# Two conditioned layers: S5 scan, sparse attention, gated feed-forward

A Trainium2 kernel in raw Bass, and a series of changes to it. Each change is traced through the code, then its result is given.

The kernel runs two layers whose matrix products stream weights through a four-slot ring: the sync engine loads, the scalar and vector engines split each weight into high and low parts, and the tensor engine multiplies. At the start, four column blocks of `ada_w` pass through the four slots of `col_raw[0]`; `by_pe` names the units that the tensor engine adds directly into `M[:, 0]`, and the vector engine sums the others into `col_acc`, which `col_sums` then adds. A slot is refilled only after `col_used` or `col_summed` shows that its previous unit was read, and `col_landed` has one semaphore per slot. Later chunks of `ada_w` are summed between weight units and stored in `grow` or `modcol`. Many dependent vector instructions are ordered by `link`, which raises `dve` and waits for a running count; within the runs, `chain_at` sets the start of that count from the entries of `links`.

## The inputs

The reference program's inputs, by name, type and shape:

~~~text
x: float32 [1, 256, 2048]
c: float32 [1, 2048]
positions: int32 [1, 256]
ada_w: float32 [2, 2048, 12288]
ada_b: float32 [2, 12288]
ln_g: float32 [2, 2, 2048]
ln_b: float32 [2, 2, 2048]
s5_in_w: float32 [1, 2048, 2048]
s5_a_re: float32 [1, 128, 64]
s5_a_im: float32 [1, 128, 64]
s5_log_dt: float32 [1, 128]
s5_b_re: float32 [1, 128, 64, 16]
s5_b_im: float32 [1, 128, 64, 16]
s5_c_re: float32 [1, 128, 16, 64]
s5_c_im: float32 [1, 128, 16, 64]
s5_d: float32 [1, 2048]
s5_glu_w: float32 [1, 2048, 4096]
s5_glu_b: float32 [1, 4096]
dsa_in_w: float32 [1, 2048, 7248]
dsa_out_w: float32 [1, 2048, 2048]
ffn_w_in: float32 [2, 2048, 11264]
ffn_w_out: float32 [2, 5632, 2048]
~~~

## The kernel

This version passes the check below. Parts that the changes do not touch are left out, as marked.

~~~python
from contextlib import ExitStack
import numpy as np
import concourse.bass as bass
from concourse import mybir
F32 = mybir.dt.float32
F32R = mybir.dt.float32r
I32 = mybir.dt.int32
ALU = mybir.AluOpType
ACT = mybir.ActivationFunctionType
AXX = mybir.AxisListType.X
ds = bass.ds
P = 128
SEQ = 256
TOK = SEQ // P
D = 2048
KT = D // P
DEPTH = 2
HEADS = 16
HD = D // HEADS
IDX_HEADS = 16
IDX_DIM = 64
TOPK = min(256, SEQ // 4)
D_FF = 5632
GROUPS = 128
GSIZE = 16
STATE = 64
ALPHA = (2.0 * DEPTH) ** 0.25
LN_EPS = 1e-5
ROPE_THETA = 10000.0
NB = 512
UK = 2
RING = 4
CW = 1024
STAGE = 2 * D // CW
COLS = 2 * STAGE
AW = 512
AU = D // P
LAPS = AU // RING
SHARED = 2
COL_PE = SHARED * LAPS
COL_DVE = STAGE * AU - COL_PE
ARING = 8
G = D // AW
STREAM = [(0, 0, 2 * D, 0, None), (G, 0, 5 * D, 1, None), (2 * G, 1, 2 * D, 0, None),
          (3 * G, 1, 0, None, 4 * KT), (5 * G, 1, 3 * D, None, 6 * KT), (7 * G, 1, 5 * D, 1, None)]
STREAMED = 8 * G
TC = 64
PAIRS = GROUPS // 2
TWO_PI = 6.283185307179586
C1 = 6.28125
C2 = float(np.float32(int((TWO_PI - C1) * 2 ** 21) / 2 ** 21))
C3 = float(np.float32(TWO_PI - C1 - C2))
ROUND = 12582912.0
MASKED = -3.0e38
TAKEN = -3.3e38
UNSEEN = 1.0e30
def shape_constants():
    out = np.zeros((P, 98), np.float32)
# ... lines 59 to 63 left out
    out[:, 97] = odd
    return out
def build(nc, x, c, positions, ada_w, ada_b, ln_g, ln_b, s5_in_w, s5_a_re, s5_a_im, s5_log_dt, s5_b_re, s5_b_im,
          s5_c_re, s5_c_im, s5_d, s5_glu_w, s5_glu_b, dsa_in_w, dsa_out_w, ffn_w_in, ffn_w_out, consts, out):
    ctx = ExitStack()
    with ctx:
        K = 1024
        MAP = {}
        top = [0]
        def region(name, size):
            MAP[name] = top[0]
            top[0] += size
# ... lines 76 to 82 left out
        ctx.enter_context(nc.sbuf_tensor("slab", [P, top[0] // 4], F32))
        def at(name, where, shape, dtype=F32, plus=0):
            return nc.alloc_sbuf_tensor_at(name, shape, dtype, offset=base + MAP[where] + plus)
        xz = at("xz", "xz", [P, TOK, D])
        hT_hi = at("hT_hi", "hT_hi", [P, KT, SEQ], F32R)
# ... lines 88 to 92 left out
        w_lo = at("w_lo", "w_lo", [P, RING, UK, NB], F32R)
        grow = at("grow", "growA", [P, 2 * D])
        ada_raw = at("ada_raw", "ada_raw", [P, ARING, AW])
        ada_acc = at("ada_acc", "ada_acc", [P, AW])
# ... lines 97 to 101 left out
        glub = at("glub", "lnrow", [P, 2, NB])
        stg = [at("stgA", "stgA", [P, TOK, NB]), at("stgB", "stgB", [P, TOK, NB])]
        ident = at("ident", "ident", [P, P])
        ones = at("ones", "ones", [P, P])
# ... lines 106 to 182 left out
        PS = [ctx.enter_context(nc.psum_tensor("psA", [P, TOK, NB], F32)),
              ctx.enter_context(nc.psum_tensor("psB", [P, TOK, NB], F32))]
        T = ctx.enter_context(nc.psum_tensor("psT", [P, 2, NB], F32))
        M = ctx.enter_context(nc.psum_tensor("psM", [P, 2, NB], F32))
        def sem(name):
            return ctx.enter_context(nc.semaphore(name))
# ... lines 189 to 216 left out
        class Run:
            def __init__(self, kind, n, w, col, row=0, units=KT // UK, layer=0, part=0, ada=(), before=None):
                self.kind, self.n, self.w, self.row, self.units = kind, n, w, row, units
                self.col = col
# ... lines 221 to 227 left out
        glu = Run("glu", 4, s5_glu_w[0], (D, 0), ada=[(0, 2, 2), (2, 4, 4)], before="s5")
        runs = [s5_in, glu]
        parts = [4, 4, 3]
        for layer in range(DEPTH):
            if layer == 1:
                runs += [Run("rope", 4, dsa_in_w[0], (0, NB), layer=1, ada=[(0, 4, 21)], before="ln"),
                         Run("v", 2, dsa_in_w[0], (2 * D, 2 * D + NB), layer=1, ada=[(0, 2, 25)]),
                         Run("idx", 1, dsa_in_w[0], (3 * D, 3 * D + NB), layer=1, ada=[(0, 1, 27)]),
                         Run("ki", 1, dsa_in_w[0], (3 * D + IDX_HEADS * IDX_DIM, 0), layer=1),
                         Run("z", 2, dsa_out_w[0], (0, NB), layer=1, part=2, before="attention")]
            done = 0
            for part, n in enumerate(parts):
                ada = [[[(0, 2, 6), (2, 4, 8)], [(0, 4, 12)], [(0, 2, 18), (2, 3, 20)]], [[(0, 4, 28)], [], []]][layer][part]
                z_ada = [[[(0, 2, 10)], [(0, 2, 16)], []], [[], [], []]][layer][part]
                runs += [Run("ff", n, ffn_w_in[layer], (done * NB, D_FF + done * NB), layer=layer, part=part, ada=ada,
                             before="ln" if part == 0 else None),
                         Run("z", 2, ffn_w_out[layer], (0, NB), row=done * NB, units=2 * n, layer=layer, part=part,
                             ada=z_ada)]
                done += n
        attn_out_chunks = 7 * G
        assert SEQ // TC == STAGE
        attn_out = next(r for r in runs if r.before == "attention")
        unit = turn = hs = aT_parts = norms = 0
        roped = 1
        use = [0, 0]
        for r in runs:
# ... lines 254 to 261 left out
            unit += r.per * r.n
            r.turns = {"u": 2, "rope": 2, "idx": 2, "ff": 1, "ki": 1}.get(r.kind, 0)
            turn += r.turns * r.n
            use[0] += r.n
            use[1] += r.n if r.blocks == 2 else 0
            roped += r.n * r.blocks if r.kind in ("rope", "idx", "ki") else 0
            aT_parts += r.n if r.kind == "ff" else 0
        runs[-1].final = True
        UNITS, TURNS, NORMS = unit, turn, norms
        AHEAD = RING - 1
        def iterations(eng, r):
            cuts = sorted({0, 1, r.n} | {a for a, b, q in r.ada} | {b for a, b, q in r.ada})
            for lo, hi in zip(cuts[:-1], cuts[1:]):
                q = next((q + lo - a for a, b, q in r.ada if a <= lo < b), None)
                if hi - lo == 1 or r is runs[0] or r is runs[-1]:
                    for i in range(lo, hi):
                        yield i, (None if q is None else q + i - lo), q
                else:
                    with eng.Fori(lo, hi) as i:
                        yield i, (None if q is None else i + (q - lo)), q
        def streamed(q_first):
            return next(e for e in reversed(STREAM) if e[0] <= q_first)
        def not_gates(q_first):
            return sum(streamed(q)[3] is None for q in range(q_first))
        def ada_at(n, per):
            return [k for k in range(AU) if 1 + k * (per - 5) // AU == n]
        def column_source(m):
            return m // (2 * STAGE), m // STAGE % 2 * 3 * D - m // STAGE * STAGE * CW
        def by_pe(m, k):
            return m < SHARED and k % RING == RING - 1
        def col_before(m, k):
            pe_units = sum(by_pe(n // AU, n % AU) for n in range(m * AU + k))
            return pe_units, m * AU + k - pe_units
        def closing(r, i):
            if not (isinstance(i, int) and i == 0):
                return r, i - 1
            before = runs.index(r) - 1
            return None if r.before or before < 0 else (runs[before], runs[before].n - 1)
        def closes(r):
            return r is runs[-1] or bool(runs[runs.index(r) + 1].before)
        def product(r, i, s):
            return r.unit + i * r.per + (s + 1) * r.units
        def cols(i, s):
            return ds(i * (2 * NB) + s * NB, NB)
        block = ctx.enter_context(nc.Block())
        @block.sync
        def _(sp):
            sp.dma_start(cst[:], consts).then_inc(in_landed, 16)
# ... lines 310 to 320 left out
            sp.dma_start(pos_i[:], positions.rearrange("b (a p) -> p (b a)", p=P), allow_slow_non_contiguous=True).then_inc(in_landed, 16)
            def column(first, i, step):
                at_ = first + i * step
                return at_ if isinstance(at_, int) else sp.snap(at_)
            def ada_unit(first, k, layer, col):
                if not (isinstance(first, int) and first + k < ARING):
                    sp.wait_ge(ada_used, first + (k - ARING + 1))
                sp.dma_start(ada_raw[:, k % ARING], ada_w[layer, k * P:(k + 1) * P, ds(col, AW)]
                             ).then_inc(ada_landed[k % ARING], 16)
            def col_unit(ring, k, layer, col):
                sp.dma_start(col_raw[ring][:, k % RING], ada_w[layer, k * P:(k + 1) * P, ds(col, CW)]
                             ).then_inc(col_landed[k % RING], 16)
            def first_col_unit(m, k):
                if m * AU + k >= RING:
                    last = divmod(m * AU + k - RING, AU)
                    if by_pe(*last):
                        sp.wait_ge(col_used, col_before(*last)[0] + 1)
                    else:
                        sp.wait_ge(col_summed, col_before(*last)[1] + 1)
                col_unit(0, k, 0, m * CW)
            def w_unit(r, n, s, k, col):
                row = r.row + k * UK * P
                sp.dma_start(w_raw[:, n % RING, :, 0:r.width],
                             r.w[row:row + UK * P, ds(col, r.width)].rearrange("(k p) n -> p k n", p=P)
                             ).then_inc(w_landed[n % RING], 16)
            for k in range(AU):
                first_col_unit(0, k)
                if k == 3:
# ... lines 349 to 361 left out
            for r in runs:
                if r is runs[0]:
                    sp.wait_ge(col_used, COL_PE)
                    sp.wait_ge(col_summed, COL_DVE)
                if r is glu:
                    sp.wait_ge(w_lo_ready, glu.unit)
                    layer, c0 = column_source(STAGE)
                    with sp.Fori(STAGE, 2 * STAGE) as m:
# ... lines 370 to 373 left out
                for i, q, q_first in iterations(sp, r):
# ... lines 375 to 380 left out
                    for n in range(r.per):
# ... lines 382 to 384 left out
                        if first and r is glu:
                            sp.wait_ge(col_used, COL_PE + STAGE * AU + (n - RING + 1))
                        elif not (first and r is runs[0]) and not (r is glu and n == r.units):
                            sp.wait_ge(w_lo_ready, u + (n - RING + 1 + early))
# ... lines 389 to 401 left out
        def _(pool):
# ... lines 403 to 428 left out
            for r in runs:
                if r.before == "ln":
                    if r.norm == 0:
                        pool.wait_ge(ps_free[1], glu.use[1] + glu.n)
                    if r.norm == 2:
                        pool.wait_ge(idx_full, TOK * IDX_HEADS)
# ... lines 435 to 446 left out
                if r is s5_in:
                    pool.wait_ge(col_added, STAGE)
                for i, q, q_first in iterations(pool, r):
                    if r.kind == "glu":
                        pool.wait_ge(ps_free[1], r.use[1] + i)
                        for which, c0 in ((0, D), (1, 0)):
                            pool.dma_start(glub[:, which], s5_glu_b[0:1, ds(i * NB + c0, NB)].to_broadcast([P, NB])).then_inc(glub_landed, 16)
                    if q is not None:
                        load_brow(q, q_first)
# ... lines 456 to 458 left out
        def _(act):
# ... lines 460 to 496 left out
            def std(norm):
                act.wait_ge(var_ready, norm + 1)
                nc.scalar.activation(rstd[:, :, 1], rstd[:, :, 0], ACT.Sqrt).then_inc(std_ready, 1)
# ... lines 500 to 506 left out
            def s5():
# ... lines 508 to 521 left out
                for ch in range(SEQ // TC):
                    b = ch % 2
                    if ch == 0:
                        act.wait_ge(w_used, glu.unit)
                        act.wait_ge(chunk_stored, 2)
                    if ch >= 2:
# ... lines 528 to 535 left out
                    if ch >= 1:
                        gelu(ch - 1)
                act.wait_ge(col_used, COL_PE + STAGE * AU)
                act.wait_ge(y_full, SEQ // TC - 1)
                for c in range(STAGE):
# ... lines 541 to 551 left out
            def attention():
                n = 0
                for t in range(TOK):
                    for h in range(IDX_HEADS):
                        act.wait_ge(idx_full, n + 1)
                        if n >= 2:
                            act.wait_ge(idx_read, n - 1)
                        else:
                            act.wait_ge(w_used, attn_out.unit)
                        nc.scalar.activation(relu[:, n % 2, 0:(t + 1) * P], PS[h % 2][:, h // 2 % 2, 0:(t + 1) * P],
                                             ACT.Relu, scale=IDX_DIM ** -0.5).then_inc(idx_relu, 1)
                        n += 1
                for a in range(TOK * HEADS + 2):
                    if a < TOK * HEADS:
                        N = (a // HEADS + 1) * P
                        act.wait_ge(lg_ready, a + 1)
                        if a >= 2:
                            act.wait_ge(pT_full, a - 1)
                        nc.scalar.activation(prob[:, a % 2, 0:N], logit[:, a % 2, 0:N], ACT.Exp, bias=soft[:, a % 4, 1:2],
                                             accum_out=soft[:, a % 4, 2:3]).then_inc(exp_done, 1)
                    if 1 <= a <= TOK * HEADS:
                        b = a - 1
                        N = (b // HEADS + 1) * P
                        act.wait_ge(pT_full, b + 1)
                        nc.scalar.activation(probT[:, b % 2, 0:N], T[:, b % 2, 0:N], ACT.Copy).then_inc(pT_ready, 1)
                    if a >= 5 and a % 4 == 1:
                        g = a // 4 - 1
                        t, h = divmod(4 * g, HEADS)
                        act.wait_ge(o_full, g + 1)
                        nc.scalar.activation(hT_hi[:, h:h + 4, t * P:(t + 1) * P],
                                             M[:, g % 2].rearrange("p (h t) -> p h t", t=P), ACT.Copy).then_inc(o_hi, 1)
            def finish(r, i, s):
                if r.kind in ("u", "v") or (r.kind == "ff" and s == 0):
                    act.wait_ge(w_used, product(r, i, s))
                if r.kind == "u":
                    nc.scalar.activation(stg[s][:], PS[s][:], ACT.Copy).then_inc(ps_free[s], 1)
                if r.kind == "ff" and s == 0:
                    act.wait_ge(ps_free[1], r.use[1] + i)
                    nc.scalar.activation(stg[0][:], PS[0][:], ACT.Silu).then_inc(ps_free[0], 1)
                if r.kind == "glu" and s == 0:
                    act.wait_ge(ps_free[0], r.use[0] + i + 1)
                    nc.scalar.activation(stg[0][:], stg[0][:], ACT.Sigmoid).then_inc(sigmoid_done, 1)
                if r.kind == "v":
                    nc.scalar.activation(v[:, :, cols(i, s)], PS[s][:], ACT.Copy).then_inc(ps_free[s], 1)
            def turned(r, i, s):
                if r.kind == "u":
                    read_T(r, i, s, uT[:, ds(i * 8 + s * 4, 4)])
                if r.kind == "rope":
                    read_T(r, i, s, qkT[:, ds(i * 8 + s * 4, 4)])
                if r.kind == "idx":
                    if s == 0:
                        act.wait_ge(row_used, 4 * (NORMS - 1))
                    read_T(r, i, s, qiT[:, 4 * s:4 * s + 4])
                if r.kind == "ff" and s == 1:
                    read_T(r, i, 0, aT_hi[:, ds(i * 4, 4)], hi=True)
                if r.kind == "ki" and s == 0:
                    read_T(r, i, 0, kiT[:])
# ... lines 609 to 644 left out
        def _(vec):
            V = nc.vector
            chain = [0]
            def link(ins):
                chain[0] += 1
                ins.then_inc(dve, 1)
                vec.wait_ge(dve, chain[0])
            def lo_unit(u, n):
                vec.wait_ge(w_hi_ready, u + (n + 1))
                V.tensor_tensor(w_lo[:, n % RING], w_raw[:, n % RING], w_hi[:, n % RING].bitcast(F32), ALU.subtract
                                ).then_inc(w_lo_ready, 1)
            def ada_unit(q, k):
                vec.wait_ge(ada_landed[k % ARING], q * (16 * AU // ARING) + 16 * (k // ARING + 1))
                if k == 0:
                    if not (isinstance(q, int) and q == 0):
                        vec.wait_ge(chunk_summed, q)
                    V.tensor_scalar(ada_acc[:], ada_raw[:, 0], csil[:, 0:1], None, ALU.mult).then_inc(ada_used, 1)
                else:
                    vec.wait_ge(ada_used, q * AU + k)
                    V.scalar_tensor_tensor(out=ada_acc[:], in0=ada_raw[:, k % ARING], scalar=csil[:, k:k + 1],
                                           in1=ada_acc[:], op0=ALU.mult, op1=ALU.add).then_inc(ada_used, 1)
            def store_chunk(q, q_first):
                chunk0, _, _, gate, column = streamed(q_first)
                vec.wait_ge(chunk_summed, q + 1)
                if gate is not None:
                    vec.wait_ge(brow_landed, (q - not_gates(q_first) + 1) * 16)
                    V.scalar_tensor_tensor(out=grow[:, ds((q - chunk0) * AW + gate * D, AW)], in0=M[:, 1], scalar=1.0,
                                           in1=brow[:], op0=ALU.add, op1=ALU.add).then_inc(chunk_stored, 1)
                else:
                    c = ds((q - chunk0) * (AW // P) + column, AW // P)
                    V.tensor_tensor(modcol[:, c], modcol[:, c], M[:, 1, 0:AW // P], ALU.add).then_inc(chunk_stored, 1)
            def col_unit(m, k):
                n = col_before(m, k)[1]
                acc = col_acc[m % 2]
                vec.wait_ge(col_landed[k % RING], (m * LAPS + k // RING + 1) * 16)
                if k == 0:
                    if m >= 2:
                        vec.wait_ge(col_added, m - 1)
                    V.tensor_scalar(acc[:], col_raw[0][:, 0], csil[:, 0:1], None, ALU.mult).then_inc(col_summed, 1)
                else:
                    vec.wait_ge(col_summed, n)
                    V.scalar_tensor_tensor(out=acc[:], in0=col_raw[0][:, k % RING], scalar=csil[:, k:k + 1],
                                           in1=acc[:], op0=ALU.mult, op1=ALU.add).then_inc(col_summed, 1)
            def col_units(m, first, end):
                for k in range(first, end):
                    if not by_pe(m, k):
                        col_unit(m, k)
            def store_columns():
                vec.wait_ge(col_added, STAGE)
                c = slice(0, STAGE * (CW // P))
                link(V.tensor_copy(modcol[:, c], M[:, 0, c]))
# ... lines 696 to 710 left out
            LIM = 3.1415925
# ... lines 712 to 826 left out
            def s5():
# ... lines 828 to 839 left out
                for ch in range(SEQ // TC):
                    b = ch % 2
                    vec.wait_ge(bu_read, KT * (ch + 1))
                    for t in range(TC):
                        for half in range(2):
# ... lines 845 to 847 left out
                            s = carry[:, :, g] if t == 0 else st[b][:, t - 1, :, g]
                            V.tensor_tensor(prod[:, :, :, g], s.unsqueeze(1).to_broadcast([P, 2, 2, 32]), lam4[:, :, :, g],
                                            ALU.mult).then_inc(rec, 1)
                        for half in range(2):
# ... lines 852 to 868 left out
                for s in range(2):
                    c = slice((STAGE + 2 * s) * (CW // P), (STAGE + 2 * s + 2) * (CW // P))
                    part = modcol[:, c].rearrange("p (a b) -> p a b", a=2)
                    ins = V.tensor_tensor(part, part, PS[s][:, :, 0:CW // P], ALU.add)
                link(ins)
                gelu_lo(SEQ // TC - 1)
            def rope(r, i, s, heads, half, table):
# ... lines 876 to 879 left out
                wide = heads * 2 * half
                for t in range(TOK):
                    at0 = t * half + (0 if table == "h" else 2 * (HD // 2))
                    shape = [P, heads, 2, half]
                    cosb, sinb = (w[:, at0:at0 + half].unsqueeze(1).unsqueeze(1).to_broadcast(shape) for w in (cos_t, sin_t))
                    src = PS[s][:, t, c0:c0 + wide].rearrange("p (h x d) -> p h x d", x=2, d=half)
                    dst = stg[s][:, t, 0:wide].rearrange("p (h x d) -> p h x d", x=2, d=half)
                    other = rt[:, 0:wide].rearrange("p (h x d) -> p h x d", x=2, d=half)
                    V.tensor_tensor(dst, src, cosb, ALU.mult)
                    link(V.tensor_tensor(other, src, sinb, ALU.mult))
                    if t == TOK - 1 and r.kind != "ki":
                        vec.sem_inc(ps_free[s], 1)
                    V.tensor_tensor(dst[:, :, 0], dst[:, :, 0], other[:, :, 1], ALU.subtract)
                    ins = V.tensor_tensor(dst[:, :, 1], dst[:, :, 1], other[:, :, 0], ALU.add)
                    if t < TOK - 1:
                        link(ins)
                return ins
            def links(r):
                return {"u": (0, 0), "v": (0, 0), "ff": (0, 0), "z": (2, 2) if r.part == 2 else (1, 1), "glu": (0, 4),
                        "rope": (3, 3), "idx": (3, 3), "ki": (0, 4)}[r.kind]
            def attention():
                vec.wait_ge(constants, 7)
                vec.wait_ge(T_full, attn_out.turn)
                link(V.tensor_scalar(off[:], causal[:], -MASKED, MASKED, ALU.mult, ALU.add))
                n = 0
                for t in range(TOK):
                    N = (t + 1) * P
                    for h in range(IDX_HEADS):
                        vec.wait_ge(idx_relu, n + 1)
                        if h == 0:
                            V.tensor_scalar(score[:, 0, 0:N], relu[:, n % 2, 0:N], wic[:, t, 0:1], None, ALU.mult
                                            ).then_inc(idx_read, 1)
                        else:
                            vec.wait_ge(idx_read, n)
                            V.scalar_tensor_tensor(out=score[:, 0, 0:N], in0=relu[:, n % 2, 0:N], scalar=wic[:, t, h:h + 1],
                                                   in1=score[:, 0, 0:N], op0=ALU.mult, op1=ALU.add).then_inc(idx_read, 1)
                        n += 1
                    vec.wait_ge(idx_read, n)
                    link(V.tensor_tensor(score[:, 1, 0:N], score[:, 0, 0:N], causal[:, t, 0:N], ALU.mult))
                    link(V.tensor_tensor(score[:, 0, 0:N], score[:, 1, 0:N], off[:, t, 0:N], ALU.add))
                    for k in range(TOPK // 8):
                        a, b = k % 2, 1 - k % 2
                        link(V.max(best[:], score[:, a, 0:N]))
                        link(V.match_replace(score[:, b, 0:N], best[:], score[:, a, 0:N], TAKEN))
                    a = TOPK // 8 % 2
                    link(V.tensor_scalar(score[:, 1 - a, 0:N], score[:, a, 0:N], (MASKED + TAKEN) / 2, None, ALU.is_le))
                    link(V.tensor_tensor(score[:, a, 0:N], score[:, 1 - a, 0:N], causal[:, t, 0:N], ALU.mult))
                    link(V.tensor_scalar(selb[:, t, 0:N], score[:, a, 0:N], -1.0, UNSEEN, ALU.add, ALU.mult))
                A = TOK * HEADS
                def o_lo(g):
                    t, h = divmod(4 * g, HEADS)
                    vec.wait_ge(o_hi, g + 1)
                    V.tensor_tensor(hT_lo[:, h:h + 4, t * P:(t + 1) * P], M[:, g % 2].rearrange("p (h t) -> p h t", t=P),
                                    hT_hi[:, h:h + 4, t * P:(t + 1) * P].bitcast(F32), ALU.subtract).then_inc(o_ready, 1)
                for a in range(A + 1):
                    if a < A:
                        t = a // HEADS
                        N = (t + 1) * P
                        vec.wait_ge(lg_full, a + 1)
                        if a >= 2:
                            vec.wait_ge(exp_done, a - 1)
                        link(V.scalar_tensor_tensor(out=logit[:, a % 2, 0:N], in0=PS[a % 2][:, a // 2 % 2, 0:N], scalar=HD ** -0.5,
                                                    in1=selb[:, t, 0:N], op0=ALU.mult, op1=ALU.add))
                        link(V.reduce_max(soft[:, a % 4, 0:1], logit[:, a % 2, 0:N], AXX))
                        V.tensor_scalar(soft[:, a % 4, 1:2], soft[:, a % 4, 0:1], -1.0, None, ALU.mult).then_inc(lg_ready, 1)
                    if a >= 1:
                        b = a - 1
                        N = (b // HEADS + 1) * P
                        vec.wait_ge(exp_done, b + 1)
                        link(V.reciprocal(soft[:, b % 4, 3:4], soft[:, b % 4, 2:3]))
                        V.tensor_scalar(prob[:, b % 2, 0:N], prob[:, b % 2, 0:N], soft[:, b % 4, 3:4], None, ALU.mult
                                        ).then_inc(p_ready, 1)
                    if a % 4 == 3 and a >= 7:
                        o_lo(a // 4 - 1)
                o_lo(A // 4 - 1)
            def chain_at(r, i, s):
                chain[0] = r.chain + i * sum(links(r)) + s * links(r)[0]
            def finish(r, i, s):
                full = r.use[s] + i + 1
                if r.kind == "z":
                    vec.wait_ge(w_used, product(r, i, s))
                    c = cols(i, s)
                    gate = 0 if r is attn_out else D
                    g = grow[:, ds(gate + i * (2 * NB) + s * NB, NB)].unsqueeze(1).to_broadcast([P, TOK, NB])
                    V.tensor_tensor(stg[s][:], PS[s][:], g, ALU.mult).then_inc(ps_free[s], 1)
                    vec.wait_ge(ps_free[s], full)
                    link(V.tensor_tensor(xz[:, :, c], xz[:, :, c], stg[s][:], ALU.add))
                    if r.part == 2:
                        for t in range(TOK):
                            ins = V.bn_stats(stats[:, t, ds(i * 2 + s, 1)].rearrange("p a b -> p (a b)"), xz[:, t, c])
                        link(ins)
                if r.kind == "glu":
                    vec.wait_ge(w_used, product(r, i, s))
                    if s == 0:
                        vec.wait_ge(glub_landed, i * 32 + 32)
                    V.tensor_tensor(stg[s][:], PS[s][:], glub[:, s].unsqueeze(1).to_broadcast([P, TOK, NB]), ALU.add
                                    ).then_inc(ps_free[s], 1)
                if r.kind == "glu" and s == 1:
                    vec.wait_ge(ps_free[1], full)
                    vec.wait_ge(sigmoid_done, i + 1)
                    link(V.tensor_tensor(stg[1][:], stg[0][:], stg[1][:], ALU.mult))
                    c = ds(i * NB, NB)
                    g = grow[:, c].unsqueeze(1).to_broadcast([P, TOK, NB])
                    link(V.tensor_tensor(stg[1][:], stg[1][:], g, ALU.mult))
                    link(V.tensor_tensor(xz[:, :, c], xz[:, :, c], stg[1][:], ALU.add))
                    for t in range(TOK):
                        ins = V.bn_stats(stats[:, t, ds(i, 1)].rearrange("p a b -> p (a b)"), xz[:, t, c])
                    link(ins)
                if r.kind == "ff" and s == 1:
                    vec.wait_ge(ps_free[0], r.use[0] + i + 1)
                    vec.wait_ge(w_used, product(r, i, 1))
                    V.tensor_tensor(stg[1][:], stg[0][:], PS[1][:], ALU.mult).then_inc(ps_free[1], 1)
                if r.kind in ("rope", "idx"):
                    heads, half, table = (4, 64, "h") if r.kind == "rope" else (8, 32, "i")
                    rope(r, i, s, heads, half, table).then_inc(rope_ready, 1)
                if r.kind == "ki":
                    link(rope(r, i, 0, 1, 32, "i"))
                    V.tensor_copy(stg[0][:, :, 64:128], stg[0][:, :, 0:64]).then_inc(rope_ready, 1)
                    V.tensor_scalar(wic[:], PS[0][:, :, 0:IDX_HEADS], IDX_HEADS ** -0.5, None, ALU.mult
                                    ).then_inc(ps_free[0], 1)
            def turned(r, i, s):
                if r.kind == "ff" and s == 1:
                    vec.wait_ge(T_hi, r.aT0 + i + 1)
                    V.tensor_tensor(aT_lo[:, ds(i * 4, 4)].rearrange("p a t -> p (a t)"), T[:].rearrange("p a t -> p (a t)"),
                                    aT_hi[:, ds(i * 4, 4)].rearrange("p a t -> p (a t)").bitcast(F32), ALU.subtract
                                    ).then_inc(T_free, 1)
            for r in runs:
                if r.before == "s5":
                    s5()
                elif r.before == "attention":
                    attention()
                if r is runs[0] or r is glu:
                    for n in range(AHEAD):
                        lo_unit(r.unit, n)
# ... lines 1014 to 1019 left out
                before = runs[runs.index(r) - 1]
                r.chain = chain[0] if r.before else before.chain + before.n * sum(links(before))
                for i, q, q_first in iterations(vec, r):
                    u = r.unit + i * r.per
                    stop = isinstance(i, int) and i == r.n - 1 and (r is runs[0] or r is runs[-1])
                    last = closing(r, i)
                    for n in range(r.per):
                        if n == 0 and last:
                            chain_at(*last, 1)
                            finish(*last, last[0].blocks - 1)
                        if r.blocks == 2 and n == r.units:
                            chain_at(r, i, 0)
                            finish(r, i, 0)
                        if not (stop and n + AHEAD >= r.per):
                            lo_unit(u, n + AHEAD)
                        if r.before == "ln" and isinstance(i, int) and i == 0 and n in (3, 6, 9, 12):
                            affine(r.norm, n // 3 - 1, ALPHA)
                        if q is not None:
                            for kk in ada_at(n, r.per):
                                ada_unit(q, kk)
                            if n == r.per - 1:
                                store_chunk(q, q_first)
                        if n == 3 and last:
                            turned(*last, last[0].blocks - 1)
                if closes(r):
                    chain_at(r, r.n - 1, 1)
                    finish(r, r.n - 1, r.blocks - 1)
                    turned(r, r.n - 1, r.blocks - 1)
            moments(NORMS)
            for chunk in range(4):
                link(normalise(chunk))
                affine(NORMS, chunk, 1.0, last=out_ready)
        @block.tensor
        def _(pe):
            MM = nc.tensor.matmul
            def turn_T(full, wait, src):
                for sem_, value in wait:
                    pe.wait_ge(sem_, value)
                if not (isinstance(full, int) and full == 1):
                    pe.wait_ge(T_free, full - 1)
                for t in range(TOK):
                    for j in range(4):
                        ins = nc.tensor.transpose(T[:, j // 2, (j % 2) * SEQ + t * P:(j % 2) * SEQ + (t + 1) * P],
                                                  src(t, j), ident[:])
                ins.then_inc(T_full, 1)
            def sum_chunk(q, q_first):
                pe.wait_ge(ada_used, (q + 1) * AU)
                if not (isinstance(q, int) and q == 0):
                    pe.wait_ge(chunk_stored, q)
                if streamed(q_first)[3] is not None:
                    ins = MM(M[:, 1], ones[:], ada_acc[:], start=True, stop=True)
                else:
                    for j in range(AW // P):
                        ins = MM(M[:, 1, j:j + 1], ada_acc[:, j * P:(j + 1) * P], ones[:, 0:1], start=True, stop=True)
                ins.then_inc(chunk_summed, 1)
            def col_product(m, j, unit, by, stop):
                return MM(M[:, 0, m * (CW // P) + j:m * (CW // P) + j + 1], unit[:, j * P:(j + 1) * P], by,
                          start=False, stop=stop)
            def col_units(m, first, end):
                for k in range(first + RING - 1, end, RING):
                    pe.wait_ge(col_landed[k % RING], m * (16 * AU // RING) + 16 * (k // RING + 1))
                    for j in range(CW // P):
                        ins = col_product(m, j, col_raw[0][:, k % RING], csil[:, k:k + 1], False)
                    ins.then_inc(col_used, 1)
            def col_sums(m):
                pe.wait_ge(col_summed, col_before(m + 1, 0)[1])
                for j in range(CW // P):
                    ins = col_product(m, j, col_acc[m % 2], ones[:, 0:1], m == STAGE - 1 and j == CW // P - 1)
                ins.then_inc(col_added, 1)
            def col_row_chunk(m):
                row = 32 * (m - STAGE)
                for k in range(AU):
                    pe.wait_ge(col_landed[k % RING], m * (16 * AU // RING) + 16 * (k // RING + 1))
                    for h in range(2):
                        ins = MM(M[row:row + 1, h], csil[:, k:k + 1], col_raw[1][:, k % RING, h * NB:(h + 1) * NB],
                                 start=k == 0, stop=k == AU - 1)
                    ins.then_inc(col_used, 1)
            pe.wait_ge(constants, 2)
            pe.wait_ge(in_landed, 16 * 9)
            nc.tensor.transpose(M[:, 0, 0:2 * KT], cdn[:], ident[0:2 * KT, 0:2 * KT])
            pe.wait_ge(bias_landed, 64)
            nc.tensor.transpose(M[:, 0, 2 * P:3 * P], biasn[:], ident[:])
            nc.tensor.transpose(M[:, 0, P:2 * P], parn[:], ident[:]).then_inc(pe_prep, 1)
            pe.wait_ge(act_prep, 4)
            pe.wait_ge(bias_ready, 1)
            MM(M[:, 0, 0:STAGE * (CW // P)], ident[:], modcol[:, 0:STAGE * (CW // P)], start=True, stop=False)
            col_units(0, 0, AU - RING)
            pe.wait_ge(dve_prep, 3)
            nc.tensor.transpose(M[:, 1, 0:P], lam_twice[0][:].rearrange("p a n -> p (a n)"), ident[:]).then_inc(pe_prep, 1)
            nc.tensor.transpose(M[:, 1, P:2 * P], lam_twice[1][:].rearrange("p a n -> p (a n)"), ident[:]).then_inc(pe_prep, 1)
            for n in range(8):
                if n >= 4:
                    pe.wait_ge(dve_prep, 6 + n - 4)
                ri, p4 = divmod(n, 4)
                for k in range(4):
                    ins = nc.tensor.transpose(PS[n % 2][:, n // 2 % 2, k * P:(k + 1) * P],
                                              Bbar[ri][:, 4 * p4 + k].rearrange("p a n -> p (a n)"), ident[:])
                ins.then_inc(pe_prep, 1)
            col_units(0, AU - RING, AU)
            col_sums(0)
            col_units(1, 0, AU)
            for n in range(16):
                if n < 4:
                    pe.wait_ge(dve_prep, 13)
                else:
                    pe.wait_ge(act_prep, 6 + n - 4)
                ri, j4 = divmod(n % 8, 4)
                for k in range(4):
                    j = 4 * j4 + k
                    src = Bdiag[ri][:, 4 * j:4 * j + 4].rearrange("p g a k -> p (g a k)") if n < 8 else \
                        Cmask[ri][:, j].rearrange("p a n -> p (a n)")
                    ins = nc.tensor.transpose(PS[n % 2][:, n // 2 % 2, k * P:(k + 1) * P], src, ident[:])
                ins.then_inc(pe_prep, 1)
            pe.wait_ge(dve_prep, 5)
            for m in range(1, STAGE):
                col_sums(m)
            def s5():
                for ch in range(SEQ // TC + 1):
# ... lines 1138 to 1150 left out
                    if ch >= 1:
                        if ch == 1:
                            pe.wait_ge(chunk_stored, 2)
                        col_row_chunk(STAGE + ch - 1)
                        b = (ch - 1) % 2
                        pe.wait_ge(states_ready, ch)
# ... lines 1157 to 1165 left out
                pe.wait_ge(rows_read, 1)
                for c in range(STAGE):
                    for j in range(CW // P):
                        ins = MM(PS[c // 2][:, c % 2, j:j + 1], col_row[32 * c:32 * c + 1, j * P:(j + 1) * P],
                                 ones[32 * c:32 * c + 1, 0:1], start=True, stop=True)
                ins.then_inc(rows_turned, 1)
            def attention():
                n = 0
                pe.wait_ge(T_free, attn_out.turn)
                pe.wait_ge(ps_free[0], attn_out.use[0])
                pe.wait_ge(ps_free[1], attn_out.use[1])
                for t in range(TOK):
                    N = (t + 1) * P
                    for h in range(IDX_HEADS):
                        if n >= 4:
                            pe.wait_ge(idx_relu, n - 3)
                        rows = slice(64 * (h % 2), 64 * (h % 2) + 64)
                        MM(PS[h % 2][:, h // 2 % 2, 0:N], qiT[rows, h // 2, t * P:(t + 1) * P], kiT[rows, 0:N],
                           start=True, stop=True).then_inc(idx_full, 1)
                        n += 1
                A = TOK * HEADS
                pe.wait_ge(idx_relu, n)
                pe.wait_ge(chunk_stored, attn_out_chunks)
                def logits(a):
                    t, h = divmod(a, HEADS)
                    N = (t + 1) * P
                    if a >= 4:
                        pe.wait_ge(lg_ready, a - 3)
                    MM(PS[a % 2][:, a // 2 % 2, 0:N], qkT[:, h, t * P:(t + 1) * P], qkT[:, HEADS + h, 0:N],
                       start=True, stop=True).then_inc(lg_full, 1)
                logits(0)
                logits(1)
                for a in range(A + 2):
                    if a + 2 < A:
                        logits(a + 2)
                    if 1 <= a <= A:
                        b = a - 1
                        pe.wait_ge(p_ready, b + 1)
                        if b >= 2:
                            pe.wait_ge(pT_ready, b - 1)
                        for k in range(b // HEADS + 1):
                            ins = nc.tensor.transpose(T[:, b % 2, k * P:(k + 1) * P], prob[:, b % 2, k * P:(k + 1) * P], ident[:])
                        ins.then_inc(pT_full, 1)
                    if a >= 2:
                        b = a - 2
                        t, h = divmod(b, HEADS)
                        pe.wait_ge(pT_ready, b + 1)
                        if b % 4 == 0 and b >= 8:
                            pe.wait_ge(o_ready, b // 4 - 1)
                        for k in range(t + 1):
                            ins = MM(M[:, b // 4 % 2, b % 4 * P:(b % 4 + 1) * P], v[:, k, h * P:(h + 1) * P],
                                     probT[:, b % 2, k * P:(k + 1) * P], start=k == 0, stop=k == t)
                        if b % 4 == 3:
                            ins.then_inc(o_full, 1)
            def turn_x(r, g):
                wait = [(x_landed, 16)] if r.before == "x" else [(xn_ready, 4 * r.norm + g + 1)]
                turn_T(r.hturn + g + 1, wait, lambda t, j: xz[:, t, g * NB + j * P:g * NB + (j + 1) * P])
# ... lines 1223 to 1283 left out
_INS = ["x", "c", "positions", "ada_w", "ada_b", "ln_g", "ln_b", "s5_in_w", "s5_a_re", "s5_a_im", "s5_log_dt", "s5_b_re",
        "s5_b_im", "s5_c_re", "s5_c_im", "s5_d", "s5_glu_w", "s5_glu_b", "dsa_in_w", "dsa_out_w", "ffn_w_in", "ffn_w_out"]
def kernel(**inputs):
# ... lines 1287 to 1290 left out
    for name in _INS:
        a = np.ascontiguousarray(inputs[name])
        arrays[f"in_{name}"] = a
        args.append(nc.dram_tensor(f"in_{name}", a.shape, mybir.dt.from_np(a.dtype), kind="ExternalInput").ap())
    arrays["in_consts"] = shape_constants()
    args.append(nc.dram_tensor("in_consts", (P, 98), F32, kind="ExternalInput").ap())
    args.append(nc.dram_tensor("out", (1, SEQ, D), F32, kind="ExternalOutput").ap())
# ... lines 1298 to 1301 left out
~~~

## The check

Each version is built for the chip and then run in the instruction-level simulator with its race detector on. The run must end, and the outputs must be finite and agree with the reference within bounds. A version can fail by a data race (a PSUM bank conflict among them), a semaphore race, a deadlock, NaN or inf, wrong values, a read of memory that it has not written, or a refusal by the build. The simulator fills memory that was never written with NaN and refuses most reads of bytes that still belong to an earlier tile.

## Change 1, to the kernel above

~~~diff
--- before.py
+++ after.py
@@ -32,12 +32,11 @@
 RING = 4
 CW = 1024
 STAGE = 2 * D // CW
-COLS = 2 * STAGE
 AW = 512
 AU = D // P
 LAPS = AU // RING
-SHARED = 2
-COL_PE = SHARED * LAPS
+PE_SLOTS = [2, 1]
+COL_PE = sum(PE_SLOTS) * LAPS
 COL_DVE = STAGE * AU - COL_PE
 ARING = 8
 G = D // AW
@@ -288,7 +287,7 @@
         def column_source(m):
             return m // (2 * STAGE), m // STAGE % 2 * 3 * D - m // STAGE * STAGE * CW
         def by_pe(m, k):
-            return m < SHARED and k % RING == RING - 1
+            return m < len(PE_SLOTS) and k % (RING // PE_SLOTS[m]) == RING // PE_SLOTS[m] - 1
         def col_before(m, k):
             pe_units = sum(by_pe(n // AU, n % AU) for n in range(m * AU + k))
             return pe_units, m * AU + k - pe_units
@@ -895,7 +894,7 @@
                         link(ins)
                 return ins
             def links(r):
-                return {"u": (0, 0), "v": (0, 0), "ff": (0, 0), "z": (2, 2) if r.part == 2 else (1, 1), "glu": (0, 4),
+                return {"u": (0, 0), "v": (0, 0), "ff": (0, 0), "z": (2, 2) if r.part == 2 else (1, 1), "glu": (1, 3),
                         "rope": (3, 3), "idx": (3, 3), "ki": (0, 4)}[r.kind]
             def attention():
                 vec.wait_ge(constants, 7)
@@ -976,11 +975,8 @@
                                     ).then_inc(ps_free[s], 1)
                 if r.kind == "glu" and s == 1:
                     vec.wait_ge(ps_free[1], full)
-                    vec.wait_ge(sigmoid_done, i + 1)
                     link(V.tensor_tensor(stg[1][:], stg[0][:], stg[1][:], ALU.mult))
                     c = ds(i * NB, NB)
-                    g = grow[:, c].unsqueeze(1).to_broadcast([P, TOK, NB])
-                    link(V.tensor_tensor(stg[1][:], stg[1][:], g, ALU.mult))
                     link(V.tensor_tensor(xz[:, :, c], xz[:, :, c], stg[1][:], ALU.add))
                     for t in range(TOK):
                         ins = V.bn_stats(stats[:, t, ds(i, 1)].rearrange("p a b -> p (a b)"), xz[:, t, c])
@@ -1041,6 +1037,11 @@
                                 store_chunk(q, q_first)
                         if n == 3 and last:
                             turned(*last, last[0].blocks - 1)
+                        if r.kind == "glu" and n == r.units + 2:
+                            vec.wait_ge(sigmoid_done, i + 1)
+                            chain_at(r, i, 0)
+                            g = grow[:, ds(i * NB, NB)].unsqueeze(1).to_broadcast([P, TOK, NB])
+                            link(V.tensor_tensor(stg[0][:], stg[0][:], g, ALU.mult))
                 if closes(r):
                     chain_at(r, r.n - 1, 1)
                     finish(r, r.n - 1, r.blocks - 1)
@@ -1076,7 +1077,7 @@
                 return MM(M[:, 0, m * (CW // P) + j:m * (CW // P) + j + 1], unit[:, j * P:(j + 1) * P], by,
                           start=False, stop=stop)
             def col_units(m, first, end):
-                for k in range(first + RING - 1, end, RING):
+                for k in (k for k in range(first, end) if by_pe(m, k)):
                     pe.wait_ge(col_landed[k % RING], m * (16 * AU // RING) + 16 * (k // RING + 1))
                     for j in range(CW // P):
                         ins = col_product(m, j, col_raw[0][:, k % RING], csil[:, k:k + 1], False)
@@ -1108,6 +1109,8 @@
             nc.tensor.transpose(M[:, 1, 0:P], lam_twice[0][:].rearrange("p a n -> p (a n)"), ident[:]).then_inc(pe_prep, 1)
             nc.tensor.transpose(M[:, 1, P:2 * P], lam_twice[1][:].rearrange("p a n -> p (a n)"), ident[:]).then_inc(pe_prep, 1)
             for n in range(8):
+                if n == 4:
+                    col_units(0, AU - RING, AU)
                 if n >= 4:
                     pe.wait_ge(dve_prep, 6 + n - 4)
                 ri, p4 = divmod(n, 4)
~~~

The change gives the tensor engine column units by `PE_SLOTS`, adds a `col_units` call at `n == 4`, and moves the glu gate multiply onto `stg[0]`. Two things are to be checked: whether every unit selected by `by_pe` enters `M[:, 0]` exactly once with `col_used` counting it once, and whether the `dve` values set by `chain_at` agree with the links issued per glu iteration.

With `PE_SLOTS = [2, 1]`, `by_pe` is true for the eight odd units of block 0. `col_units(0, 0, AU - RING)` takes six, and `col_units(0, AU - RING, AU)` takes 13 and 15. That call stands both at `n == 4` and after the loop, so two units are visited and counted twice.

At `n == 4`, unit 13 brings `col_used` to 7, the count that `first_col_unit` awaits before loading unit 1 of block 1 into slot 1. The vector engine takes that unit as its tenth, and `col_summed` at 10 releases unit 5 of block 1 into slot 1, its sixth load. The repeated call waits for `col_landed[1]` at 64, four loads, and reads slot 1 as unit 13. That read races with the sixth load. The extra terms are the second fault, visible only once outputs are compared.

The glu counts agree: one link in the unit loop from `r.chain` + 4i, three in `finish` from `r.chain` + 4i + 1, as `(1, 3)` says.

Verdict: it fails with a data race.

Result: the version failed with a data race.

~~~text
RaceCondition: Single-core race (core 0)
READ(col_raw0_64) without proper synchronization with prior op WRITE(col_raw0_64) that updates col_landed1 to 96, but this READ only waited on col_landed1 >= 80. The prior op is SDMA packets on HWDGE queue of SP (qSPDynamicHW) engines 0,1,2,3,4,5,6,7,8,9,10,11,12,13,14,15 (#38 on engine 0).
Prior Instruction I-211 :  SP DMACopy wait:S[col_summed]>=10 out=[dt.float32@col_raw0_64_set+1024:[[4096, 128], [1, 1024]]] in=[dt.float32@in_ada_w_set+7865344:[[12288, 128], [1, 1024]]] queue=qSPDynamicHW mode=Copy oob_is_err=True cce_op=AluOpType.bypass single_packet=False ant_dge_precooked=True  update:S[col_landed1]+=16
[cut]
~~~

## Change 2, to the kernel above

This one passes the check and is taken as given; some later changes start from it.

~~~diff
--- before.py
+++ after.py
@@ -895,7 +895,7 @@
                         link(ins)
                 return ins
             def links(r):
-                return {"u": (0, 0), "v": (0, 0), "ff": (0, 0), "z": (2, 2) if r.part == 2 else (1, 1), "glu": (0, 4),
+                return {"u": (0, 0), "v": (0, 0), "ff": (0, 0), "z": (2, 2) if r.part == 2 else (1, 1), "glu": (1, 3),
                         "rope": (3, 3), "idx": (3, 3), "ki": (0, 4)}[r.kind]
             def attention():
                 vec.wait_ge(constants, 7)
@@ -976,11 +976,8 @@
                                     ).then_inc(ps_free[s], 1)
                 if r.kind == "glu" and s == 1:
                     vec.wait_ge(ps_free[1], full)
-                    vec.wait_ge(sigmoid_done, i + 1)
                     link(V.tensor_tensor(stg[1][:], stg[0][:], stg[1][:], ALU.mult))
                     c = ds(i * NB, NB)
-                    g = grow[:, c].unsqueeze(1).to_broadcast([P, TOK, NB])
-                    link(V.tensor_tensor(stg[1][:], stg[1][:], g, ALU.mult))
                     link(V.tensor_tensor(xz[:, :, c], xz[:, :, c], stg[1][:], ALU.add))
                     for t in range(TOK):
                         ins = V.bn_stats(stats[:, t, ds(i, 1)].rearrange("p a b -> p (a b)"), xz[:, t, c])
@@ -1041,6 +1038,11 @@
                                 store_chunk(q, q_first)
                         if n == 3 and last:
                             turned(*last, last[0].blocks - 1)
+                        if r.kind == "glu" and n == r.units + 2:
+                            vec.wait_ge(sigmoid_done, i + 1)
+                            chain_at(r, i, 0)
+                            g = grow[:, ds(i * NB, NB)].unsqueeze(1).to_broadcast([P, TOK, NB])
+                            link(V.tensor_tensor(stg[0][:], stg[0][:], g, ALU.mult))
                 if closes(r):
                     chain_at(r, r.n - 1, 1)
                     finish(r, r.n - 1, r.blocks - 1)
~~~

## Change 3, on top of change 2

~~~diff
--- before.py
+++ after.py
@@ -895,7 +895,7 @@
                         link(ins)
                 return ins
             def links(r):
-                return {"u": (0, 0), "v": (0, 0), "ff": (0, 0), "z": (2, 2) if r.part == 2 else (1, 1), "glu": (1, 3),
+                return {"u": (0, 0), "v": (0, 0), "ff": (0, 0), "z": (2, 2) if r.part == 2 else (1, 1), "glu": (0, 4),
                         "rope": (3, 3), "idx": (3, 3), "ki": (0, 4)}[r.kind]
             def attention():
                 vec.wait_ge(constants, 7)
~~~

The change sets the glu entry of `links` back to `(0, 4)`, leaving the gate multiply on `stg[0]` in the unit loop. Two things are to be checked: whether each `link` in the glu `finish` waits for a `dve` count that includes its own instruction, and whether the sum of the entry equals the links that one glu iteration issues.

In the version it starts from, each glu iteration issues its gate multiply as a link in the unit loop and three more links in `finish`. With `(0, 4)`, `chain_at(r, i, 0)` starts at `r.chain` + 4i, and the gate multiply correctly waits for 4i + 1. `chain_at(r, i, 1)` adds `links(r)[0]`, now 0, so it also starts at 4i.

The product into `stg[1]` is the instruction that raises `dve` to 4i + 2, but its `link` waits for 4i + 1, which the gate multiply has already supplied. The next instruction adds `stg[1]` to `xz` with the product possibly still in the pipe. The Trainium skill's page "VectorE: DVE Perf Modes" states that the drain between vector instructions does not make such a read safe, so `stg[1]` races. The addition's own link is one short as well, which exposes `bn_stats` to `xz`, but that read comes after.

The sum is 0 + 4, and 1 + 3 links are issued, so the starts `r.chain` + 4i of later glu iterations stay right and no wait is unreachable; the fault is the missing order.

Verdict: it fails with a data race.

Result: the version failed with a data race.

~~~text
RaceCondition: Single-core race (core 0)
READ(stgB_69) without proper synchronization with prior op WRITE(stgB_69) which is DVE instruction #1799, but this READ is only synchronized with DVE instructions through #1798.
Prior Instruction I-10561 : DVE TensorTensor wait:S[psB_free]>=3 out=[dt.float32@stgB_69_set:[[1024, 128], [1, 1024]]] in=[dt.float32@stgA_68_set:[[1024, 128], [1, 1024]], dt.float32@stgB_69_set:[[1024, 128], [1, 1024]]] op=AluOpType.mult  update:S[dve]++1
Current Instruction I-10563 : DVE TensorTensor wait:S[dve]>=33 out=[dt.float32@xz_49_set:[[4096, 128], [2048, 2], [1, 512]]] in=[dt.float32@xz_49_set:[[4096, 128], [2048, 2], [1, 512]], dt.float32@stgB_69_set:[[1024, 128], [1, 1024]]] op=AluOpType.add  update:S[dve]++1
~~~

## Change 4, on top of change 2

This one passes the check and is taken as given; a later change starts from it.

~~~diff
--- before.py
+++ after.py
@@ -32,12 +32,11 @@
 RING = 4
 CW = 1024
 STAGE = 2 * D // CW
-COLS = 2 * STAGE
 AW = 512
 AU = D // P
 LAPS = AU // RING
-SHARED = 2
-COL_PE = SHARED * LAPS
+PE_SLOTS = [2, 1]
+COL_PE = sum(PE_SLOTS) * LAPS
 COL_DVE = STAGE * AU - COL_PE
 ARING = 8
 G = D // AW
@@ -288,7 +287,7 @@
         def column_source(m):
             return m // (2 * STAGE), m // STAGE % 2 * 3 * D - m // STAGE * STAGE * CW
         def by_pe(m, k):
-            return m < SHARED and k % RING == RING - 1
+            return m < len(PE_SLOTS) and k % (RING // PE_SLOTS[m]) == RING // PE_SLOTS[m] - 1
         def col_before(m, k):
             pe_units = sum(by_pe(n // AU, n % AU) for n in range(m * AU + k))
             return pe_units, m * AU + k - pe_units
@@ -1078,7 +1077,7 @@
                 return MM(M[:, 0, m * (CW // P) + j:m * (CW // P) + j + 1], unit[:, j * P:(j + 1) * P], by,
                           start=False, stop=stop)
             def col_units(m, first, end):
-                for k in range(first + RING - 1, end, RING):
+                for k in (k for k in range(first, end) if by_pe(m, k)):
                     pe.wait_ge(col_landed[k % RING], m * (16 * AU // RING) + 16 * (k // RING + 1))
                     for j in range(CW // P):
                         ins = col_product(m, j, col_raw[0][:, k % RING], csil[:, k:k + 1], False)
@@ -1110,6 +1109,8 @@
             nc.tensor.transpose(M[:, 1, 0:P], lam_twice[0][:].rearrange("p a n -> p (a n)"), ident[:]).then_inc(pe_prep, 1)
             nc.tensor.transpose(M[:, 1, P:2 * P], lam_twice[1][:].rearrange("p a n -> p (a n)"), ident[:]).then_inc(pe_prep, 1)
             for n in range(8):
+                if n == 4:
+                    col_units(0, AU - RING, AU)
                 if n >= 4:
                     pe.wait_ge(dve_prep, 6 + n - 4)
                 ri, p4 = divmod(n, 4)
@@ -1117,7 +1118,6 @@
                     ins = nc.tensor.transpose(PS[n % 2][:, n // 2 % 2, k * P:(k + 1) * P],
                                               Bbar[ri][:, 4 * p4 + k].rearrange("p a n -> p (a n)"), ident[:])
                 ins.then_inc(pe_prep, 1)
-            col_units(0, AU - RING, AU)
             col_sums(0)
             col_units(1, 0, AU)
             for n in range(16):
~~~

## Change 5, to the kernel above

This one passes the check and is taken as given; a later change starts from it.

~~~diff
--- before.py
+++ after.py
@@ -32,7 +32,6 @@
 RING = 4
 CW = 1024
 STAGE = 2 * D // CW
-COLS = 2 * STAGE
 AW = 512
 AU = D // P
 LAPS = AU // RING
~~~

## Change 6, on top of change 5

~~~diff
--- before.py
+++ after.py
@@ -894,7 +894,7 @@
                         link(ins)
                 return ins
             def links(r):
-                return {"u": (0, 0), "v": (0, 0), "ff": (0, 0), "z": (2, 2) if r.part == 2 else (1, 1), "glu": (0, 4),
+                return {"u": (0, 0), "v": (0, 0), "ff": (0, 0), "z": (2, 2) if r.part == 2 else (1, 1), "glu": (1, 3),
                         "rope": (3, 3), "idx": (3, 3), "ki": (0, 4)}[r.kind]
             def attention():
                 vec.wait_ge(constants, 7)
~~~

The change sets the glu entry of `links` from `(0, 4)` to `(1, 3)` and leaves the glu instructions as they are. Two things are to be checked: whether `chain_at(r, i, 1)` starts from the `dve` count reached when `finish` issues its first link for that block, and whether the entry's sum equals the links of one iteration, so that `r.chain` + 4i of later glu iterations is right.

`finish` for glu issues no link when `s == 0` and four when `s == 1`: the product, the gate multiply, the addition to `xz` and `bn_stats`. With `(1, 3)`, `chain_at(r, i, 1)` starts at `r.chain` + 4i + 1, one more than the links issued by then. For i = 0, write c for `r.chain`; `dve` stands at c when `finish` begins.

The product raises `dve` to c + 1. Its `link` sets `chain[0]` to c + 2 and executes `vec.wait_ge(dve, chain[0])`. The next instruction to raise `dve` is the gate multiply of `stg[1]`, which stands behind that wait on the vector engine's own queue. The wait needs the gate multiply, and the gate multiply needs the wait, so the vector engine stops at c + 1.

The sum, 1 + 3 = 4, equals the four links of an iteration, so the starts `r.chain` + 4i of later glu iterations would be right; they are not reached. Behind the stopped engine, `ada_used` and `w_lo_ready` no longer rise, the sync engine cannot refill its rings, and the other engines run out of data.

Verdict: it deadlocks.

Result: the version deadlocked.

~~~text
DeadlockException: Deadlock detected!
simulate(): machine quiescent with 9 timeline(s) still parked — deadlock:
  Core 0: DVE waits for an instruction of its own.
  The program has branches, so an instruction said to be still to come may never run.
  Core 0: DVE is stuck at I-10561 (TensorTensor, kernel.py:982): dve (Sem148) is 33 and must be >= 34. DVE I-10561 (TensorTensor, kernel.py:982) would add 1, but DVE is stuck at it; 226 more instructions would add to it.
  Core 0: PL is stuck at I-25436 (FusedRegOps, just before kernel.py:452): psB_free (Sem131) is 3 and must be >= 4. ACT I-5573 (Activation, kernel.py:594) would add 1, but comes 713 instructions after I-4307, where ACT is stuck; 34 more instructions would add to it.
[cut]
~~~

## Change 7, to the kernel above

~~~diff
--- before.py
+++ after.py
@@ -1115,7 +1115,6 @@
                     ins = nc.tensor.transpose(PS[n % 2][:, n // 2 % 2, k * P:(k + 1) * P],
                                               Bbar[ri][:, 4 * p4 + k].rearrange("p a n -> p (a n)"), ident[:])
                 ins.then_inc(pe_prep, 1)
-            col_units(0, AU - RING, AU)
             col_sums(0)
             col_units(1, 0, AU)
             for n in range(16):
~~~

The change deletes the tensor engine's call `col_units(0, AU - RING, AU)` that stood before `col_sums(0)`. Two things are to be checked: whether every unit that `by_pe` assigns to the tensor engine is still added into `M[:, 0]`, and whether `col_used` still reaches the counts that `first_col_unit` and the wait for `COL_PE` require.

`by_pe` assigns units 3, 7, 11 and 15 of block 0 to the tensor engine. The remaining call for block 0, `col_units(0, 0, AU - RING)`, runs `range(3, 12, 4)` and takes 3, 7 and 11. Unit 15 is never added into `M[:, 0]`, and the vector engine skips it because its loop tests `not by_pe(m, k)`. The missing term would spoil the values, but the program stops earlier.

`col_used` stands at 3 after block 0. `col_sums(0)` awaits only `col_summed` at 12, the vector engine's twelve units, so the tensor engine goes on to `col_units(1, 0, AU)`. Its first unit, k = 3, waits for `col_landed[3]` at 64 + 16 = 80, the fifth load into slot 3.

That load is unit 3 of block 1. `first_col_unit` finds `last` to be (0, 15), and waits for `col_used` at 3 + 1 = 4. Only the tensor engine's next unit can raise `col_used` from 3 to 4, and that unit is the one waiting for the load. Sync waits for the tensor engine, the tensor engine waits for sync, and neither moves.

Verdict: it deadlocks.

Result: the version deadlocked.

~~~text
DeadlockException: Deadlock detected!
simulate(): machine quiescent with 52 timeline(s) still parked — deadlock:
  core 0 I-14634: parked on DeviceAcquire { device: Engine { engine: PE, component: WAIT_STAGE }, role: OTHER, parts: DeviceParts { mask: 65535, mode: 0 } }
  core 0 I-14634: parked on SemWait { wait: SyncWait { sync_type: semaphore, id: 122, ant_name: Some("col_landed3"), wait_mode: sem_ge_imm, wait_value: Some(80), wait_reg: None }, receive_overhead_ns: 29 }
  core 0 I-14635: parked on DeviceAcquire { device: Engine { engine: PE, component: WAIT_STAGE }, role: OTHER, parts: DeviceParts { mask: 65535, mode: 0 } }
  core 0 I-14636: parked on DeviceAcquire { device: Engine { engine: PE, component: WAIT_STAGE }, role: OTHER, parts: DeviceParts { mask: 65535, mode: 0 } }
[cut]
~~~

## Change 8, on top of change 4

~~~diff
--- before.py
+++ after.py
@@ -1077,7 +1077,7 @@
                 return MM(M[:, 0, m * (CW // P) + j:m * (CW // P) + j + 1], unit[:, j * P:(j + 1) * P], by,
                           start=False, stop=stop)
             def col_units(m, first, end):
-                for k in (k for k in range(first, end) if by_pe(m, k)):
+                for k in range(first + RING - 1, end, RING):
                     pe.wait_ge(col_landed[k % RING], m * (16 * AU // RING) + 16 * (k // RING + 1))
                     for j in range(CW // P):
                         ins = col_product(m, j, col_raw[0][:, k % RING], csil[:, k:k + 1], False)
~~~

The change makes the tensor engine's `col_units` step through its range by `RING` again, while `by_pe` keeps following `PE_SLOTS`. Two things are to be checked: whether the units visited by `col_units` are exactly those for which `by_pe` is true, and whether `col_used` reaches the counts that `col_before` and `COL_PE` make the sync engine wait for.

In the version it starts from, `PE_SLOTS = [2, 1]` makes `by_pe` true for all odd units of block 0. `col_units(0, 0, AU - RING)` now runs `range(3, 12, 4)` and takes 3, 7 and 11. Units 1, 5, 9 and 13 are read by neither engine, since the vector engine skips whatever `by_pe` claims. Their terms would be missing from `M[:, 0]`, but no output is reached.

Sync loads units 0 to 3 without a wait. The tensor engine takes unit 3 and raises `col_used` to 1. Unit 5 awaits `col_before(0, 1)[0] + 1` = 1, so it is loaded although unit 1 was never read. Unit 7 has `last` (0, 3); `col_before` counts unit 1 ahead of it, so `first_col_unit` awaits `col_used` at 1 + 1 = 2.

The tensor engine's next unit is k = 7, which waits for `col_landed[3]` at 32. That is the load of unit 7, held back until `col_used` is 2, and only the matmuls of k = 7 would make it 2. The two engines wait for each other, with `col_used` left at 1.

Verdict: it deadlocks.

Result: the version deadlocked.

~~~text
DeadlockException: Deadlock detected!
simulate(): machine quiescent with 52 timeline(s) still parked — deadlock:
  core 0 I-14564: parked on DeviceAcquire { device: Engine { engine: PE, component: WAIT_STAGE }, role: OTHER, parts: DeviceParts { mask: 65535, mode: 0 } }
  core 0 I-14564: parked on SemWait { wait: SyncWait { sync_type: semaphore, id: 122, ant_name: Some("col_landed3"), wait_mode: sem_ge_imm, wait_value: Some(32), wait_reg: None }, receive_overhead_ns: 29 }
  core 0 I-14565: parked on DeviceAcquire { device: Engine { engine: PE, component: WAIT_STAGE }, role: OTHER, parts: DeviceParts { mask: 65535, mode: 0 } }
  core 0 I-14566: parked on DeviceAcquire { device: Engine { engine: PE, component: WAIT_STAGE }, role: OTHER, parts: DeviceParts { mask: 65535, mode: 0 } }
[cut]
~~~
